# A change to a kernel

A Trainium2 kernel in raw Bass. Each change is traced through the code before it is run; then its result is given, and at the end why.

## The inputs

From the reference program:

~~~python
D_MODEL = 2048
BATCH = 1
SEQ = 512
DEPTH = 1
DEC_BATCH = 1
DEC_SEQ = 64
PAST_LEN = 512
CHUNK = 64
LEFT_CHUNKS = 8
ATT_WINDOW = LEFT_CHUNKS * CHUNK
BAND = ATT_WINDOW + CHUNK
D_ATT = D_MODEL // 2
D_SSM = D_MODEL - D_ATT
HEAD_DIM = 64
N_ATT_HEADS = D_ATT // HEAD_DIM
REL_CLIP = 2 * CHUNK
SSM_GROUP = 16
N_SSM_GROUPS = D_SSM // SSM_GROUP
SSM_STATE = 64
PEER_HEADS = 8
PEER_TOPK = 16
N_KEYS = 128
N_EXPERTS = N_KEYS * N_KEYS
PEER_DKEY = 256
PEER_DHALF = PEER_DKEY // 2
PEER_BLOCK = 128
DN_ALPHA = (2.0 * DEPTH) ** 0.25
DN_BETA = (8.0 * DEPTH) ** -0.25
LN_EPS = 1e-5
RMS_EPS = 1e-6
kernel_name = 'hybrid_stream_encoder_chunkattn_s5_peer_step'
~~~

The reference program's inputs, by name, type and shape:

~~~text
x_prompt: float32 [1, 512, 2048]
x_sample: float32 [1, 64, 2048]
cache_attn_k: float32 [1, 1, 512, 16, 64]
cache_attn_v: float32 [1, 1, 512, 16, 64]
state_ssm_re: float32 [1, 1, 64, 64]
state_ssm_im: float32 [1, 1, 64, 64]
w_in: float32 [1, 2048, 4096]
rel_bias: float32 [1, 16, 257]
norm_attn_g: float32 [1, 1024]
ssm_a_re: float32 [1, 64, 64]
ssm_a_im: float32 [1, 64, 64]
ssm_log_dt: float32 [1, 64]
ssm_b_re: float32 [1, 64, 64, 16]
ssm_b_im: float32 [1, 64, 64, 16]
ssm_c_re: float32 [1, 64, 16, 64]
ssm_c_im: float32 [1, 64, 16, 64]
ssm_d: float32 [1, 64, 16]
ssm_glu_w: float32 [1, 64, 16, 16]
ssm_glu_b: float32 [1, 64, 16]
norm_ssm_g: float32 [1, 1024]
w_out: float32 [1, 2048, 2048]
ln1_g: float32 [1, 2048]
ln1_b: float32 [1, 2048]
peer_wq: float32 [1, 2048, 2048]
peer_keys: float32 [1, 8, 2, 128, 128]
peer_u: float32 [1, 16384, 2048]
peer_v: float32 [1, 16384, 2048]
ln2_g: float32 [1, 2048]
ln2_b: float32 [1, 2048]
~~~

## The kernel

This version passes the check below. Parts that the changes do not touch are left out, as marked.

~~~python
import math
from contextlib import ExitStack
import numpy as np
import concourse.bass as bass
from concourse import mybir
F32 = mybir.dt.float32
U32 = mybir.dt.uint32
ALU = mybir.AluOpType
ACT = mybir.ActivationFunctionType
AX = mybir.AxisListType
P = 128
D = 2048
KT = D // P
TP, TS = 512, 64
T = TP + TS
CH = 64
H, DH = 16, 64
NPAIR = H // 2
REL = 128
EXT = 6 * P
BW = TP + P
GRP, SG, SN = 64, 16, 64
SL = 8
GP = GRP // 2
NW = SL + 1
PH, TOPK, NKEY = 8, 16, 128
KK = PH * TOPK
NA = TS + P
NB = T - NA
CA, CB = NA // SL, NB // SL
CSMP = TS // SL
TILES = [(TS, P), (0, TS), (NA, P), (NA + P, P), (NA + 2 * P, P)]
STEPS = [KK, KK // 2, KK, KK, KK]
NT = len(TILES)
MIXCOL = [P, 0, NA, NA + P, NA + 2 * P]
NGA = 2
NGU = 3
D0 = TILES[NGU][0]
NSD = T - D0
EB = 128
EC = 16
EAHEAD = 32
NE = 2 * KK
ALPHA = 2.0 ** 0.25
LN_EPS, RMS_EPS = 1e-5, 1e-6
NEG = -1e30
LOWEST = -3.0e38
HIGHEST = 3.0e38
MAGIC = 12582912.0
# ... lines 50 to 52 left out
PI_IN = 3.1415925
W_U, W_Q, W_K, W_V, W_MIX, W_WQ = 0, 8, 16, 24, 32, 48
N_UA, N_VA, N_KA, N_QA = 0, 8, 16, 24
N_UB = [48, 49, 66, 67, 68, 69, 70, 71]
N_MA, N_WA = 32, 50
N_VB, N_KB, N_QB = 72, 80, 88
N_MB, N_WB = 96, 112
NSLAB = 128
DEALT = (0, 3, 6)
NDEALT = len(DEALT) * GP // 8
def dealt(g):
    return len(DEALT) * (g // 8) + DEALT.index(g % 8) if g % 8 in DEALT else None
def slab_weight(n):
    for first, w, count in ((N_UA, W_U, 8), (N_VA, W_V, 8), (N_KA, W_K, 8), (N_QA, W_Q, 8), (N_MA, W_MIX, 16), (N_WA, W_WQ, 16), (N_VB, W_V, 8),
                            (N_KB, W_K, 8), (N_QB, W_Q, 8), (N_MB, W_MIX, 16), (N_WB, W_WQ, 16)):
        if first <= n < first + count:
            return w + n - first
    return W_U + N_UB.index(n)
ROWS = ([("u", 0, s) for s in range(STEPS[0])] + [("u", 1, s) for s in range(STEPS[1])]
# ... lines 72 to 80 left out
NR = len(ROWS)
SLOT_FROM = [0, 0, TOPK, TOPK, STEPS[0] + 6, R_U2 + 16]
def ring():
    held = [None] * len(SLOT_FROM)
    turns = [0] * len(SLOT_FROM)
    out = []
    for i in range(NR):
        free = [j for j in range(len(SLOT_FROM)) if i >= SLOT_FROM[j]]
        j = min(free, key=lambda j: (-1 if held[j] is None else held[j], j))
        turns[j] += 1
        out.append((j, turns[j], held[j]))
        held[j] = i
    return out
PLACE = ring()
PARTS = [(0, 0, KK), (1, 0, KK // 2), (2, 0, KK // 2), (2, KK // 2, KK // 2)]
FIRST, LAST = [p[:2] for p in PARTS], [(t, lo + n) for t, lo, n in PARTS]
NACT = len(PARTS)
UNITS_A = [u for m in range(NPAIR) for u in ((m, 0, -1), (m, 0, 0), (m, 1, 0))]
UNITS_B = [(m, hh, j) for m in range(NPAIR) for j in (1, 2, 3) for hh in range(2)]
UNITS = UNITS_A + UNITS_B
NUA, NUB = len(UNITS_A), len(UNITS_B)
PER = {0: 3, 1: 6}
class Chain:
    def __init__(self, eng, sem):
        self.eng, self.sem, self.n = eng, sem, 0
    def __call__(self, ins):
        ins.then_inc(self.sem, 1)
        self.n += 1
        self.eng.wait_ge(self.sem, self.n)
    def zero(self):
        if self.n:
            self.eng.sem_clear(self.sem)
        self.n = 0
def build(nc, a, o):
    ctx = ExitStack()
    with ctx:
        sem = lambda name: ctx.enter_context(nc.semaphore(name))
        arena = ctx.enter_context(nc.sbuf_tensor("arena", [P, 53120], F32))
        low = ctx.enter_context(nc.psum_tensor("low", [P, 2048], F32))
        acc = ctx.enter_context(nc.psum_tensor("acc", [P, 2048], F32))
        L = [low[:, 512 * j:512 * j + 512] for j in range(4)]
        def at(off, n, parts=P):
            return arena[0:parts, off:off + n]
        CONST, GWO, FO, WO, KO, VO, VSO, XO = 0, 768, 1792, 6656, 10752, 15360, 18432, 19456
        H1, H2, H3, H4, H5, H6, H7, H8 = 25600, 28672, 31744, 34880, 35904, 38080, 42176, 44224
# ... lines 126 to 133 left out
        GW = at(GWO, 1024).rearrange("p (m n) -> p m n", m=8)
# ... lines 135 to 137 left out
        kT = at(KO, 8 * T).rearrange("p (m t) -> p m t", m=8)
        vA = at(VO, 8 * NA).rearrange("p (m t) -> p m t", m=8)
        vB = at(VO, 8 * NB).rearrange("p (m t) -> p m t", m=8)
        qA = at(46848, 8 * NA).rearrange("p (m t) -> p m t", m=8)
# ... lines 142 to 159 left out
        GT = [at(FO + 2208 + 256 * j, 256) for j in range(4)]
        KE = [at(FO + 3232 + 256 * j, 256, SG) for j in range(2)]
# ... lines 162 to 167 left out
        relb = at(KO, 257, H)
        ext = at(KO + 320, EXT, H)
        zer = at(KO + 1100, 896)
        tm = [at(49408 + 512 * i, 512).rearrange("p (g h) -> p g h", g=GP) for i in range(4)]
        VsP = at(VSO, 8 * P)
        VsS = at(48384, 8 * P)
        cK = [at(VO + 1536 + 512 * j, 512) for j in range(2)]
        cV = [at(50944 + 512 * j, 512).rearrange("p (k n) -> p k n", k=4) for j in range(2)]
        MbA = [at(H3 + 256 * j, 256).rearrange("p (h c) -> p h c", h=2) for j in range(2)]
        MbS = [at(H3 + 512 + T * j, T) for j in range(2)]
        dgA = [at(H3 + 2560 + 128 * j, 128) for j in range(2)]
        StA = [at(H6 + 576 * j, 576) for j in range(2)]
        PTA = [at(H2 + 1024 + 640 * j, 640) for j in range(2)]
        qS = at(FO + 3744, 8 * P).rearrange("p (m t) -> p m t", m=8)
        MbB = [at(XO + 1280 * j, 1280).rearrange("p (h c) -> p h c", h=2) for j in range(2)]
        dgB = [at(XO + 2560 + 128 * j, 128) for j in range(2)]
        StB = [at(XO + 2816 + 512 * j, 512) for j in range(2)]
        PTB = [at(XO + 3840 + 512 * j, 512) for j in range(2)]
        VsB = [at(XO + 4864 + 384 * j, 384) for j in range(2)]
        st = [at(XO + 5632 + 4 * j, 4) for j in range(2)]
        stA = [at(H3 + 2816 + 4 * j, 4) for j in range(2)]
        yA = at(49408, 8 * NA)
        tokA = at(50944, 8 * NA).rearrange("p (m t) -> p m t", m=8)
        gtA = at(H7, 8 * NA)
        sqA = at(39872, 8 * NA)
        rsA = [at(41408 + NA * j, NA) for j in range(2)]
        yB = at(H2, 8 * NB)
# ... lines 195 to 234 left out
        uscrA = nc.dram_tensor("u_scratch_a", [1024, SL, CA], F32).ap()
        uscrB = nc.dram_tensor("u_scratch_b", [1024, SL, CB], F32).ap()
        yscrA = nc.dram_tensor("y_scratch_a", [1024, SL, CA], F32).ap()
        yscrB = nc.dram_tensor("y_scratch_b", [1024, SL, CB], F32).ap()
        kext = nc.dram_tensor("kernel_scratch", [GRP, SG, 15 * SG], F32).ap()
        tscr = nc.dram_tensor("toeplitz_scratch", [GP, P, 2, P], F32).ap()
        cscr = nc.dram_tensor("c_scratch", [GP, P, 2, P], F32).ap()
        gscr = nc.dram_tensor("g_scratch", [GP, P, 2 * P], F32).ap()
        escr = nc.dram_tensor("distance_scratch", [H, EXT], F32).ap()
        mscr = nc.dram_tensor("bias_scratch", [H, P, BW], F32).ap()
        x1scr = nc.dram_tensor("x1_scratch", [NT, P, D], F32).ap()
        vscr = nc.dram_tensor("v_scratch", [2, P, D], F32).ap()
        ascr = nc.dram_tensor("expert_scratch", [EB * P * NSD, 1], F32).ap()
# ... lines 248 to 261 left out
        t_made = [sem(f"t_made{j}") for j in range(2)]
        h_ready = sem("h_ready")
        y_in = [sem(f"y_in{j}") for j in range(8)]
        y_done, y_out, y_stored, y_moved = (
            [sem(f"{n}_{g}") for g in "ab"] for n in ("y_done", "y_out", "y_stored", "y_moved"))
        kv_out, outs = sem("kv_out"), sem("outputs_stored")
        a_in = [sem(f"a_in{j}") for j in range(2)]
        vt_done, vt_out = sem("vt_done"), sem("vt_out")
        sc_done, mn_ready, ex_done, p_ready, pt_done, pt_out, o_done, o_out = (
            sem(n) for n in ("sc_done", "mn_ready", "ex_done", "p_ready", "pt_done", "pt_out", "o_done", "o_out"))
        gw_ready, yd_ready, gelu_done, gate_done, sig_done, gated = (
            sem(n) for n in ("gw_ready", "yd_ready", "gelu_done", "gate_done", "sig_done", "ssm_gated"))
        sq_ready, sq_used, rt_done, rs_used, cat_ready = (
# ... lines 275 to 297 left out
        def _(sp):
            def weights(first, count):
                for n in range(first, first + count):
                    if n >= 2:
                        sp.wait_ge(slab_done, n - 1)
                    sp.dma_start(wring[n % 2].rearrange("p k c -> p (k c)"), a["w"][slab_weight(n)]
                                 ).then_inc(w_in[n % 2], 16)
            def ca_store(g):
                sp.wait_ge(ca_built, g + 1)
                sp.dma_start(cscr[g], CAz[g % 4][:, :, SG:NW * SG]).then_inc(ca_stored[g % 4], 16)
            def gt_store(g):
                sp.wait_ge(gt_ready, g + 1)
                sp.dma_start(gscr[g], GT[g % 4]).then_inc(gt_stored[g % 4], 16)
            def y_tables(group, g):
                if g >= 8:
                    sp.wait_ge(y_done[group], g - 7)
                sp.wait_ge(t_made[g // 16], 16 * 16)
                sp.dma_start(Tt[g % 8].rearrange("p g n -> p (g n)"), tscr[g].rearrange("p g n -> p (g n)")
                             ).then_inc(y_in[g % 8], 16)
                sp.dma_start(CAy[g % 8], cscr[g]).then_inc(y_in[g % 8], 16)
            def pair_in(group, m):
                b = m % 2
                if m >= 2:
                    sp.wait_ge(o_done, (0, NUA)[group] + PER[group] * (m - 1))
                if group == 0:
                    sp.dma_start(cK[b], a["ck"][m]).then_inc(a_in[b], 16)
                    sp.dma_start(cV[b].rearrange("p k n -> p (k n)"), a["cv"][m]).then_inc(a_in[b], 16)
                    for hh in range(2):
                        sp.dma_start(MbS[b][64 * hh:64 * hh + 64], mscr[2 * m + hh, 0:TS, 0:T]).then_inc(a_in[b], 16)
                    sp.dma_start(MbA[b], mscr[2 * m:2 * m + 2].rearrange("h p c -> p h c")[:, :, TP:BW]
                                 ).then_inc(a_in[b], 16)
                else:
                    sp.dma_start(MbB[b], mscr[2 * m:2 * m + 2].rearrange("h p c -> p h c")).then_inc(a_in[b], 16)
            def tokens(t, xin):
                t0, n = TILES[t]
                for r0 in range(0, P, n):
                    sp.dma_start(xin[r0:r0 + n], a["x_tok"][t0:t0 + n, :]).then_inc(xt_in, 16)
# ... lines 335 to 356 left out
            weights(N_QA + 1, 1)
            sp.wait_ge(mscr_made, 16)
            for i in range(6):
                for g in range(8 + 4 * i, 12 + 4 * i):
                    y_tables(0, g)
                weights(N_QA + 2 + i, 1)
                if i < 2:
                    pair_in(0, i)
            sp.wait_ge(y_out[0], 2)
            for t in range(SL):
                sp.dma_start(yscrA.rearrange("(g h) s c -> s h g c", h=SG)[t],
                             U8A[t * SG:(t + 1) * SG]).then_inc(y_stored[0], 16)
            sp.wait_ge(slab_out, N_VA + 8)
            sp.dma_start(o["v_t"].rearrange("(m p) t -> p m t", p=P)[:, :, 0:NA], vA).then_inc(kv_out, 16)
            for m in range(2, NPAIR):
                pair_in(0, m)
            weights(N_MA, 2)
            sp.wait_ge(cat_ready, 2)
            sp.wait_ge(kv_out, 16)
            sp.dma_start(lngA, a["ln1_g"].partition_broadcast(P)).then_inc(ln_in, 16)
            sp.dma_start(lnbA, a["ln1_b"].partition_broadcast(P)).then_inc(ln_in, 16)
# ... lines 378 to 389 left out
            def g_table(g):
                if g >= 8:
                    sp.wait_ge(s_done, GP + g - 7)
                sp.dma_start(GTb[g % 8], gscr[g]).then_inc(g_in[g % 8], 16)
# ... lines 394 to 414 left out
            sp.wait_ge(slab_out, N_QB)
            sp.dma_start(o["k_t"].rearrange("(m p) t -> p m t", p=P), kT).then_inc(kv_out, 16)
            sp.dma_start(o["v_t"].rearrange("(m p) t -> p m t", p=P)[:, :, NA:T], vB).then_inc(kv_out, 16)
            sp.wait_ge(slab_done, N_QB + 8)
# ... lines 419 to 433 left out
            def experts_in(j):
                if j >= 4:
                    sp.wait_ge(ud_used, j - 3)
                sp.dma_start(ud[j % 4].rearrange("p k e -> p (k e)"), a["ut"][j]).then_inc(ud_in[j % 4], 16)
            def products_out(j):
                sp.wait_ge(a_out, j + 1)
                sp.dma_start(ascr.rearrange("(j p t) o -> j p (t o)", p=P, t=NSD)[j], astg[j % 4]
                             ).then_inc(a_st[j % 4], 16)
            def early_sums():
                sp.wait_ge(idx_ready, PH + NT - 1)
                sp.wait_ge(v_stored, 32)
                sp.dma_start(x1f[0], x1scr[0]).then_inc(early_in, 16)
                sp.dma_start(vsum[0], vscr[0]).then_inc(early_in, 16)
                sp.dma_start(x1f[1][0:TS], x1scr[1, 0:TS, :]).then_inc(early_in, 16)
                sp.dma_start(vsum[1][0:TS], vscr[1, 0:TS, :]).then_inc(early_in, 16)
                sp.dma_start(vsum[2][0:TS], vscr[1, TS:P, :]).then_inc(early_in, 16)
            for j in range(EB):
                experts_in(j)
# ... lines 452 to 469 left out
        def _(pool):
# ... lines 471 to 479 left out
            shifted = bass.AP(tensor=escr.tensor, offset=P - 1, ap=[[EXT, H], [-1, P], [1, BW]])
            def toeplitz(hf):
                pairs = slice(GP // 2 * hf, GP // 2 * hf + GP // 2)
                for b in range(2):
                    pool.wait_ge(ke_stored[b], 16 * 8 * (hf + 1))
                for k in range(SL):
                    for g2 in range(2):
                        pool.dma_start(tscr.rearrange("a (k h) g n -> g k h a n", k=SL)[g2, k][:, pairs, :],
                                       kext.rearrange("(a g) h n -> g h a n", g=2)[g2, :, pairs, k * SG:k * SG + P]
                                       ).then_inc(t_made[hf], 16)
            pool.wait_ge(tables, 1)
            for g in range(GP):
# ... lines 492 to 533 left out
            def e_products(e):
                q = e // EC
                if e % EC == 0 and q >= 4:
                    pool.wait_ge(act_ready, NACT + q - 3)
                pool.indirect_dma_start(
                    out=dots[:, 3 * KK + e:3 * KK + e + 1], out_offset=None, in_=ascr,
                    in_offset=bass.IndirectOffsetOnAxis(ap=idxe[:, e:e + 1], axis=0)).then_inc(e_got[q % 4], 16)
            def sum_store(k):
                pool.wait_ge(staged, k + 1)
                pool.dma_start(vscr[k], vstage).then_inc(v_stored, 16)
# ... lines 544 to 560 left out
        def _(act):
# ... lines 562 to 577 left out
            nc.scalar.activation(cosv, tb, ACT.Sin).then_inc(trig, 1)
            def out_of(n, dst, src, scale=None):
                act.wait_ge(slab_done, n + 1)
                if scale is None:
                    nc.scalar.copy(dst, src).then_inc(slab_out, 1)
                else:
                    nc.scalar.activation(dst, src, ACT.Copy, scale=scale).then_inc(slab_out, 1)
            def u_out(n, m, dst, width):
                out_of(n, dst[:, m], L[n % 2][:, 0:width].rearrange("p (c s) -> p s c", s=SL))
            def u_store(group, uP, uscr, count):
                act.wait_ge(slab_out, count)
                act.dma_start(uscr.rearrange("(m p) s c -> p m (s c)", p=P),
                              uP.rearrange("p m s c -> p m (s c)")).then_inc(u_stored[group], 16)
            def u_move(group, uscr, U8):
                act.wait_ge(u_stored[group], 16)
                for k in range(SL):
                    act.dma_start(U8[k * SG:(k + 1) * SG],
                                  uscr.rearrange("(g h) s c -> s h g c", h=SG)[SL - 1 - k]).then_inc(u_moved[group], 16)
            for m in range(8):
                u_out(N_UA + m, m, uPA, NA)
            u_store(0, uPA, uscrA, 8)
            def g_out(g):
                act.wait_ge(gtr, g + 1)
                if g >= 4:
                    act.wait_ge(s_done, g - 3)
                    act.wait_ge(gt_stored[g % 4], 16 * (g // 4))
                nc.scalar.copy(GT[g % 4], gtp[g % 2]).then_inc(gt_ready, 1)
            def state_out(g):
                act.wait_ge(s_done, g + 1)
                nc.scalar.copy(HsA[:, :, g, 1:CA + 1],
                               L[2 + g % 2][:, 0:2 * CA].rearrange("p (r c) -> p r c", r=2)
                               ).then_inc(s_out, 1)
# ... lines 610 to 633 left out
            nc.scalar.copy(VsP, acc[:, 0:1024])
            nc.scalar.copy(VsS[0:TS], acc[0:TS, 1024:2048]).then_inc(vt_out, 1)
            for i in range(5, 8):
                k_last(i)
            def q_out(i):
                n = N_QA + i
                act.wait_ge(slab_done, n + 1)
                for hh in range(2):
                    h64 = slice(64 * hh, 64 * hh + 64)
                    nc.scalar.activation(qS[h64, i, h64], L[n % 2][h64, 0:TS], ACT.Copy, scale=DH ** -0.5)
                nc.scalar.activation(qA[:, i], L[n % 2][:, 0:NA], ACT.Copy, scale=DH ** -0.5).then_inc(slab_out, 1)
            act.wait_ge(zero_done, 2)
            for b in range(2):
# ... lines 647 to 652 left out
                                             "p (g c) -> p g c", c=CA))
                ins.then_inc(y_out[0], 1)
                q_out(4 * b + 3)
            def exp(u):
                b = u < NUA
                rows, keys = shape(u)
                S, stat = (StB, StA)[b][u % 2], (st, stA)[b][u % 2]
                act.wait_ge(mn_ready, u + 1)
                nc.scalar.activation(S[0:rows, 0:keys], S[0:rows, 0:keys], ACT.Exp, bias=stat[0:rows, 0:1],
                                     scale=-1.0, accum_out=stat[0:rows, 1:2]).then_inc(ex_done, 1)
            def shape(u):
                j = UNITS[u][2]
                return (P, T) if j < 0 else (P, P * (j + 1))
            def p_out(u):
                rows, keys = shape(u)
                PT = (PTB, PTA)[u < NUA][u % 2]
                act.wait_ge(pt_done, u + 1)
                if u >= 2:
                    act.wait_ge(o_done, u - 1)
                if keys == T:
                    nc.scalar.copy(PT[:, 0:TP], L[2])
                    nc.scalar.copy(PT[0:TS, TP:TP + P], L[1][0:TS, 0:P]).then_inc(pt_out, 1)
                else:
                    nc.scalar.copy(PT[:, 0:keys], L[2][:, 0:keys]).then_inc(pt_out, 1)
            def o_copy(group, m):
                act.wait_ge(o_done, (0, NUA)[group] + PER[group] * (m + 1))
                if group == 0:
                    src = L[(3, 0)[m % 2]]
                    for hh in range(2):
                        h64 = slice(64 * hh, 64 * hh + 64)
                        nc.scalar.copy(qA[h64, m, 0:TS], src[h64, h64])
                    nc.scalar.copy(qA[:, m, TS:NA], src[:, P:2 * P]).then_inc(o_out, 1)
                else:
                    nc.scalar.copy(qB[:, m, :], L[3][:, 0:NB]).then_inc(o_out, 1)
            exp(0)
            for u in range(NUA):
                if u + 1 < NUA:
                    exp(u + 1)
                p_out(u)
                if u % 3 == 0 and u:
                    o_copy(0, u // 3 - 1)
            o_copy(0, NPAIR - 1)
            act.wait_ge(consts_in, 16 * 8)
            act.wait_ge(o_out, NPAIR)
            nc.scalar.activation(sqA, qA.rearrange("p m t -> p (m t)"), ACT.Square).then_inc(sq_ready, 1)
            act.wait_ge(yd_ready, 1)
            nc.scalar.activation(yA, yA, ACT.Gelu).then_inc(gelu_done, 1)
# ... lines 700 to 710 left out
            def slabs_out(first, count, dst, width):
                for i in range(count):
                    out_of(first + i, dst[:, i, :], L[(first + i) % 2][:, 0:width])
            def ln1_stats(t):
                act.wait_ge(var_ready, t + 1)
                nc.scalar.activation(lnr[:, 0:1], bna[:, 1:2], ACT.Sqrt, bias=eps_ln).then_inc(sd_ready, 1)
            def ln1_out(t):
                t0, n = TILES[t]
                ab, base, banks = (catA, 0, L[2:4]) if t < NGA else (catB, NA, L[0:2])
                for c in range(4):
                    act.wait_ge(x1t_done, 4 * t + c + 1)
                    nc.scalar.copy(half(ab, c)[:, :, t0 - base:t0 - base + n],
                                   banks[c % 2].rearrange("p (q t) -> p q t", q=4)[:, :, 0:n]).then_inc(x1t_out, 1)
                act.dma_start(x1scr[t], x1s[t]).then_inc(x1_stored, 16)
            def scores(t):
                src = acc if t < NGA else low
                if t == NGA:
                    act.wait_ge(x1_stored, 16 * NT)
                for c in range(4):
                    act.wait_ge(score_done, 4 * t + (4 if t == 1 else c + 1))
                    ins = nc.scalar.copy(scored[t][:, 512 * c:512 * c + 512], src[:, 512 * c:512 * c + 512])
                ins.then_inc(score_out, 1)
            def gates(t):
                act.wait_ge(gx, t + 1)
                nc.scalar.activation(rowg[t], rowg[t], ACT.Exp).then_inc(ge, 1)
            def activated(k):
                t, lo, n = PARTS[k]
                act.wait_ge(dots_ready, k + 1)
                if k:
                    act.wait_ge(wts_ready, min(k, NGU))
                nc.scalar.activation(gl[:, lo:lo + n], dots[:, t * KK + lo:t * KK + lo + n], ACT.Gelu
                                     ).then_inc(act_ready, 1)
            def chunk(q):
                act.wait_ge(e_got[q % 4], 16 * EC * (q // 4 + 1))
                act.wait_ge(wts_ready, max(NACT, NACT + q - 7))
                nc.scalar.activation(gl[:, EC * (q % 8):EC * (q % 8) + EC],
                                     dots[:, 3 * KK + EC * q:3 * KK + EC * q + EC], ACT.Gelu).then_inc(act_ready, 1)
            def products(lo, hi_):
                for j in range(lo, hi_):
                    act.wait_ge(ud_used, j + 1)
                    if j >= 4:
                        act.wait_ge(a_st[j % 4], 16 * (j // 4))
                    nc.scalar.copy(astg[j % 4], L[j % 4][:, 0:NSD]).then_inc(a_out, 1)
            def ln2(k, t):
                n = TILES[t][1]
                act.wait_ge(var2, k + 1)
                nc.scalar.activation(lnr[0:n, 0:1], bna[0:n, 1:2], ACT.Sqrt, bias=eps_ln[0:n]).then_inc(sd2, 1)
            def mixed_a(first):
                for i in range(16):
                    act.wait_ge(slab_done, first + i + 1)
                    src = L[(first + i) % 2]
                    nc.scalar.copy(mixA[:, i, 0:TS], src[:, 0:TS])
                    nc.scalar.copy(mixA[:, i, TS:TS + NA], src[:, 0:NA]).then_inc(slab_out, 1)
            def even_out(t):
                act.wait_ge(used, R_V3 + KK * (t - NGU) + KK - 1)
                nc.scalar.copy(x1f[t], acc[:, :]).then_inc(halved, 1)
            mixed_a(N_MA)
            ln1_stats(0)
# ... lines 769 to 776 left out
            act.wait_ge(score_out, 2)
            nc.scalar.copy(acc[:, :], x1s[0]).then_inc(placed, 1)
            for q in range(2, 8):
                u_out(N_UB[q], q, uPB, NB)
# ... lines 781 to 828 left out
            def v_out(m):
                act.wait_ge(vt_done, m + 2)
                if m >= 2:
                    act.wait_ge(o_done, NUA + 6 * (m - 1))
                nc.scalar.copy(VsB[m % 2], L[2][:, 0:NB]).then_inc(vt_out, 1)
            v_out(0)
# ... lines 835 to 848 left out
            o_copy(1, NPAIR - 1)
            act.wait_ge(o_out, 2 * NPAIR)
            for m in range(8):
                act.wait_ge(sq_used, 10 + max(m - 1, 0))
# ... lines 853 to 897 left out
        def _(dve):
# ... lines 899 to 945 left out
            def times(dr, di, ar, ai, br, bi):
                link(tt(ta, ar, br, ALU.mult))
                link(tt(tb, ai, bi, ALU.mult))
                link(tt(dr, ta, tb, ALU.subtract))
                link(tt(ta, ar, bi, ALU.mult))
                link(tt(tb, ai, br, ALU.mult))
                link(tt(di, ta, tb, ALU.add))
# ... lines 953 to 960 left out
            def g_build(g):
                wv = lambda t: t[:, g, 0:SL].unsqueeze(1).unsqueeze(3).to_broadcast([P, 2, SL, SG])
                bv = lambda t: t[:, :, g, :].unsqueeze(2).to_broadcast([P, 2, SL, SG])
                if g >= 2:
                    dve.wait_ge(k_done, g - 1)
                tt(tD[0], wv(Wr), bv(BrBi), ALU.mult)
                link(tt(tD[1], wv(Wi), bv(NBiBr), ALU.mult))
                link(tt(Gb[g % 2], tD[0], tD[1], ALU.add))
                dve.sem_inc(g_built, 1)
                link.zero()
# ... lines 971 to 993 left out
            def carried(Hs, b):
                full = [P, 2, GP, 8]
                sP, sQ = (scan[q].rearrange("p (r g k) -> p r g k", r=2, g=GP) for q in range(2))
                e = Hs[:, :, :, 8 * b:8 * b + 1].to_broadcast(full)
                dst = Hs[:, :, :, 8 * b + 1:8 * b + 9]
                link(tt(sP, e, Mp[:, 0].unsqueeze(1).to_broadcast(full), ALU.mult))
                link(tt(sQ, e, Mp[:, 1].unsqueeze(1).to_broadcast(full), ALU.mult))
                link(tt(dst, dst, sP, ALU.add))
                link(tt(dst[:, 0], dst[:, 0], sQ[:, 1], ALU.subtract))
                link(tt(dst[:, 1], dst[:, 1], sQ[:, 0], ALU.add))
# ... lines 1004 to 1019 left out
                         glw[:, m, :].unsqueeze(1).to_broadcast([P, 8, SG]),
                         blk.rearrange("p (g k) -> p g k", g=8), ALU.mult)
            ins.then_inc(gw_ready, 1)
            def front(u):
                m, hh, j = UNITS[u]
                A = u < NUA
                b = m % 2
                Mb = (MbB, MbA)[A][b]
                S, stat = (StB, StA)[A][u % 2], (st, stA)[A][u % 2]
                if u in (0, NUA) or UNITS[u - 1][0] != m:
                    dve.wait_ge(a_in[b], 80 * (m // 2 + 1) if A else 80 * 4 + 16 * (m // 2 + 1))
                    link(nc.vector.memset(Mb[0:CH, :, P - CH:P] if A else Mb[0:CH, :, BW - CH:BW], NEG))
                dve.wait_ge(sc_done, u + 1)
                if u >= 2:
                    dve.wait_ge(pt_done, u - 1)
                if j < 0:
                    rows, keys, bias = P, T, MbS[b]
                elif j == 0:
                    rows, keys, bias = P, P, Mb[:, hh, :]
                else:
                    rows, keys, bias = P, P * (j + 1), Mb[:, hh, TP - P * j:BW]
                src = acc[0:rows, 1024 * (u % 2):1024 * (u % 2) + keys] if A else L[u % 2][:, 0:keys]
                nc.vector.tensor_tensor_reduce(S[0:rows, 0:keys], src, bias, -1.0, HIGHEST, ALU.add, ALU.min,
                                               accum_out=stat[0:rows, 0:1]).then_inc(mn_ready, 1)
            def back(u):
                A = u < NUA
                rows = P
                stat, dg = (st, stA)[A][u % 2], (dgB, dgA)[A][u % 2]
                dve.wait_ge(ex_done, u + 1)
                link(nc.vector.reciprocal(stat[0:rows, 2:3], stat[0:rows, 1:2]))
                ts_(dg[0:rows, 0:rows], ident[0:rows, 0:rows], stat[0:rows, 2:3], None, ALU.mult).then_inc(p_ready, 1)
            front(0)
            for u in range(NUA):
                if u + 1 < NUA:
                    front(u + 1)
                back(u)
                if u == 16:
                    dve.wait_ge(y_moved[0], 16)
                    for m in range(8):
                        ym = yA[:, NA * m:NA * m + NA]
                        ins = stt(ym, uPA[:, m].rearrange("p s c -> p (s c)"), dvec[:, m:m + 1], ym, ALU.mult, ALU.add)
# ... lines 1061 to 1075 left out
            ins.then_inc(cat_ready, 1)
            def ln1(t, xin, xhat, lng, lnb, src, between):
                n = TILES[t][1]
                dve.wait_ge(xt_in, 16 * (1, 3, 6, 6, 6)[t])
                dve.wait_ge(ln_in, 32 if t < NGA else 64)
                dve.wait_ge(mt_done, t + 1)
                stt(xhat, xin, ALPHA, src[:, :], ALU.mult, ALU.add).then_inc(res_ready, 1)
                dve.wait_ge(res_ready, t + 1)
                if t == 0:
# ... lines 1085 to 1098 left out
            def top16(v, ix, x, x2):
                link(nc.vector.max(v[:, 0:8], x))
                link(nc.vector.max_index(ix[:, 0:8], v[:, 0:8], x))
                link(nc.vector.match_replace(x2, v[:, 0:8], x, LOWEST))
                link(nc.vector.max(v[:, 8:16], x2))
                link(nc.vector.max_index(ix[:, 8:16], v[:, 8:16], x2))
            def head(t, h):
                for c in range(2):
                    top16(hv[:, 16 * c:16 * c + 16], hi[:, 16 * c:16 * c + 16],
                          scored[t][:, 256 * h + P * c:256 * h + P * c + P], sh2[:, P * c:P * c + P])
                link(nc.vector.tensor_copy(i12[:, :, h, :], hi.rearrange("p (c k) -> p c k", c=2)))
                cd = cand.rearrange("p (a b) -> p a b", a=TOPK)
                link(tt(cd, hv[:, 0:16].unsqueeze(2).to_broadcast([P, TOPK, TOPK]),
                        hv[:, 16:32].unsqueeze(1).to_broadcast([P, TOPK, TOPK]), ALU.add))
                top16(topv[:, h, :], topp[:, 16 * h:16 * h + 16], cand, cand2)
                link.zero()
# ... lines 1115 to 1143 left out
            def logits(t):
                tt(rowg[t].rearrange("p (h k) -> p h k", h=PH), topv, topv[:, :, 0:1].to_broadcast([P, PH, TOPK]),
                   ALU.subtract).then_inc(gx, 1)
                dve.wait_ge(gx, t + 1)
# ... lines 1148 to 1164 left out
            def gate(t):
                rv = rowg[t].rearrange("p (h k) -> p h k", h=PH)
                dve.wait_ge(ge, t + 1)
                link(nc.vector.reduce_sum(hs8, rv, AX.X))
                link(nc.vector.reciprocal(hs8, hs8))
                link(tt(wts[:, t * KK:(t + 1) * KK].rearrange("p (h k) -> p h k", h=PH), rv,
                        hs8.unsqueeze(2).to_broadcast([P, PH, TOPK]), ALU.mult))
                if STEPS[t] < KK:
                    link(nc.vector.tensor_copy(wts[TS:P, t * KK:t * KK + STEPS[t]],
                                               wts[TS:P, t * KK + STEPS[t]:(t + 1) * KK]))
                link.zero()
            def weighted(k):
                t, lo, n = PARTS[k]
                dve.wait_ge(act_ready, k + 1)
                wv_ = wts[:, t * KK + lo:t * KK + lo + n]
                link(tt(wv_, wv_, gl[:, lo:lo + n], ALU.mult))
                dve.sem_inc(wts_ready, 1)
            def weighted_chunk(q):
                dve.wait_ge(act_ready, NACT + q + 1)
                wv_ = wts[:, 3 * KK + EC * q:3 * KK + EC * q + EC]
                link(tt(wv_, wv_, gl[:, EC * (q % 8):EC * (q % 8) + EC], ALU.mult))
                dve.sem_inc(wts_ready, 1)
            def place(t, src):
                link(nc.vector.tensor_copy(acc[:, :], src))
                dve.sem_inc(placed, 1)
# ... lines 1190 to 1238 left out
            def rows(n=1):
                for _ in range(n):
                    at_row[0] += 1
                    one_row(next(order))
            def rows_to(i):
                rows(i - at_row[0])
# ... lines 1245 to 1376 left out
        def _(pe):
            mm = nc.tensor.matmul
            def slab(n, rhs, width, between=None):
                pe.wait_ge(w_in[n % 2], 16 * (n // 2 + 1))
                if n >= 2:
                    pe.wait_ge(slab_out, n - 1)
                for k in range(KT):
                    ins = mm(L[n % 2][:, 0:width], wring[n % 2][:, k, :], rhs(k), start=k == 0, stop=k == KT - 1)
                    if k == KT - 1:
                        ins.then_inc(slab_done, 1)
                    elif between:
                        between(k)
# ... lines 1389 to 1393 left out
            def g_turn(g):
                pe.wait_ge(g_built, g + 1)
                if g >= 2:
                    pe.wait_ge(gt_ready, g - 1)
                for r in range(2):
                    ins = nc.tensor.transpose(gtp[g % 2][:, P * r:P * r + P],
                                              Gb[g % 2][:, r].rearrange("p k h -> p (k h)"), ident)
                ins.then_inc(gtr, 1)
            hf = lambda g2: slice(64 * g2, 64 * g2 + 64)
            def state_in(g):
                pe.wait_ge(gt_ready, g + 1)
                pe.wait_ge(u_moved[0], 16 * SL)
                if g >= 2:
                    pe.wait_ge(s_out, g - 1)
                for r in range(2):
                    for g2 in range(2):
                        ins = mm(L[2 + g % 2][hf(g2), CA * r:CA * r + CA], GT[g % 4][:, P * r + 64 * g2:P * r + 64 * g2 + 64],
                                 U8A[:, 2 * g + g2, :], start=True, stop=True)
                ins.then_inc(s_done, 1)
# ... lines 1413 to 1442 left out
            pe.wait_ge(h_ready, 1)
            def y_pair(group, g, dst, U8, Hs, width):
                pe.wait_ge(y_in[g % 8], 32 * (g // 8 + 1 + 4 * group))
                for g2 in range(2):
                    d = dst[g2]
                    mm(d, Tt[g % 8][:, g2, :], U8[:, 2 * g + g2, :], start=True, stop=False)
                    for r in range(2):
                        ins = mm(d, CAy[g % 8][hf(g2), r, :], Hs[hf(g2), r, g, 0:width], start=False, stop=r == 1)
                ins.then_inc(y_done[group], 1)
            def y_first(g):
                c0 = 512 * (g // 16) + CA * (g % 16)
                y_pair(0, g, [acc[:, 1024 * g2 + c0:1024 * g2 + c0 + CA] for g2 in range(2)], U8A, HsA, CA)
            def four(first):
                def between(k):
                    if k % 4 == 0:
                        y_first(first + k // 4)
                return between
            for i in range(8):
                slab(N_QA + i, xa, NA, four(4 * i))
            pe.wait_ge(y_out[0], 2)
            def score(u):
                m, hh, j = UNITS[u]
                A = u < NUA
                b = m % 2
                if u in (0, NUA) or UNITS[u - 1][0] != m:
                    pe.wait_ge(a_in[b], 80 * (m // 2 + 1) if A else 80 * 4 + 16 * (m // 2 + 1))
                if u >= 2:
                    pe.wait_ge(mn_ready, u - 1)
                if j < 0:
                    sc = acc[:, 1024 * (u % 2):1024 * (u % 2) + T]
                    mm(sc[:, 0:TP], qS[:, m, :], cK[b], start=True, stop=True)
                    ins = mm(sc[:, TP:T], qS[:, m, :], kT[:, m, 0:TS], start=True, stop=True)
                elif j == 0:
                    ins = mm(acc[:, 1024 * (u % 2):1024 * (u % 2) + P], qA[hf(hh), m, TS:NA], kT[hf(hh), m, TS:NA],
                             start=True, stop=True)
                else:
                    n = P * (j + 1)
                    ins = mm(L[u % 2][:, 0:n], qB[hf(hh), m, P * (j - 1):P * j], kT[hf(hh), m, TS:TS + n],
                             start=True, stop=True)
                ins.then_inc(sc_done, 1)
            def turn(u):
                j = UNITS[u][2]
                S, dg = ((StB, StA)[u < NUA][u % 2], (dgB, dgA)[u < NUA][u % 2])
                pe.wait_ge(p_ready, u + 1)
                if u:
                    pe.wait_ge(pt_out, u)
                if j < 0:
                    for k in range(4):
                        mm(L[2][:, P * k:P * k + P], S[:, P * k:P * k + P], dg, start=True, stop=True)
                    ins = mm(L[1][0:TS, 0:P], S[:, TP:T], dg, start=True, stop=True)
                else:
                    for k in range(j + 1):
                        ins = mm(L[2][:, P * k:P * k + P], S[:, P * k:P * k + P], dg, start=True, stop=True)
                ins.then_inc(pt_done, 1)
            def values(u):
                m, hh, j = UNITS[u]
                A = u < NUA
                b = m % 2
                PT = (PTB, PTA)[A][u % 2]
                pe.wait_ge(pt_out, u + 1)
                if u in (0, NUA) or UNITS[u - 1][0] != m:
                    pair = m if A else NPAIR + m
                    if A and m >= 2:
                        pe.wait_ge(o_out, m - 1)
                    if not A:
                        pe.wait_ge(o_out, pair)
                        pe.wait_ge(vt_out, m + 2)
                own = P * m + 64 * hh
                if j < 0:
                    d = L[(3, 0)[m % 2]][:, 0:P]
                    for k in range(4):
                        mm(d, cV[b][:, k, :], PT[:, P * k:P * k + P], start=k == 0, stop=False)
                    ins = mm(d, VsS[0:TS, own:own + P], PT[0:TS, TP:TP + P], start=False, stop=True)
                else:
                    d = L[(3, 0)[m % 2]][hf(hh), P:2 * P] if A else L[3][hf(hh), P * (j - 1):P * j]
                    for k in range(j + 1):
                        vs = VsP[:, own:own + 64] if k == 0 else VsB[b][:, P * (k - 1) + 64 * hh:P * (k - 1) + 64 * hh + 64]
                        ins = mm(d, vs, PT[:, P * k:P * k + P], start=k == 0, stop=k == j)
                ins.then_inc(o_done, 1)
            pe.wait_ge(slab_out, N_QA + 8)
            score(0)
            score(1)
            for u in range(NUA):
                if u + 2 < NUA:
                    score(u + 2)
                turn(u)
                if u:
                    values(u - 1)
            values(NUA - 1)
            pe.wait_ge(gw_ready, 1)
            pe.wait_ge(pt_out, NUA)
            pe.wait_ge(mn_ready, NUA)
            pe.wait_ge(o_out, NPAIR)
            pe.wait_ge(sq_ready, 1)
            for m in range(8):
# ... lines 1538 to 1548 left out
            def residual(t, mix, base, dst):
                c0 = MIXCOL[t] - base
                for f in range(KT):
                    ins = nc.tensor.transpose(dst[:, P * f:P * f + P], mix[:, f, c0:c0 + P], ident)
                ins.then_inc(mt_done, 1)
            def turned(t, banks):
                pe.wait_ge(x1_ready, t + 1)
                for c in range(4):
                    if 4 * t + c >= 2:
                        pe.wait_ge(x1t_out, 4 * t + c - 1)
                    for q in range(4):
                        f = 4 * c + q
                        ins = nc.tensor.transpose(banks[c % 2][:, P * q:P * q + P], x1s[t][:, P * f:P * f + P], ident)
                    ins.then_inc(x1t_done, 1)
            def scores(t, qp, base, keys, dst):
                c0 = MIXCOL[t] - base
                if t:
                    pe.wait_ge(score_out, t)
                for c in range(4):
                    for q in range(4):
                        ins = mm(dst[:, 512 * c + P * q:512 * c + P * q + P], qp[:, 4 * c + q, c0:c0 + P],
                                 keys[:, P * (4 * c + q):P * (4 * c + q) + P], start=True, stop=True)
                    ins.then_inc(score_done, 1)
# ... lines 1572 to 1597 left out
            def s_pair(g):
                b = g // 4
                if g % 4 == 0 and b >= 2:
                    pe.wait_ge(s_out, GP + b - 1)
                pe.wait_ge(g_in[g % 8], 16 * (g // 8 + 1))
                for r in range(2):
                    for g2 in range(2):
                        c0 = 2 * CB * (g % 4) + CB * r
                        ins = mm(L[2 + b % 2][hf(g2), c0:c0 + CB],
                                 GTb[g % 8][:, P * r + 64 * g2:P * r + 64 * g2 + 64], U8B[:, 2 * g + g2, :],
                                 start=True, stop=True)
                ins.then_inc(s_done, 1)
            def y_second(g):
                if g % 8 == 0 and g:
                    pe.wait_ge(y_out[1], g // 8)
                c0 = 1024 + CB * (g % 8)
                y_pair(1, g, [low[:, c0 + 512 * g2:c0 + 512 * g2 + CB] for g2 in range(2)], U8B, HsB, CB)
            def eight(pair, first):
                def between(k):
                    if k % 2 == 0:
                        pair(first + k // 2)
                return between
# ... lines 1620 to 1637 left out
            def squares(first):
                for m in range(8):
                    pe.wait_ge(sq_ready, first + m + 1)
                    mm(L[2][:, 0:NB], ones, sqB[m % 2], start=m == 0, stop=m == 7).then_inc(sq_used, 1)
            squares(2)
            pe.wait_ge(rt_done, 3)
            pe.wait_ge(slab_out, N_QB + 8)
            def v_turn(m):
                if m:
                    pe.wait_ge(pt_out, NUA + 6 * m)
                for k in range(3):
                    ins = nc.tensor.transpose(L[2][:, P * k:P * k + P], vB[:, m, P * k:P * k + P], ident)
                ins.then_inc(vt_done, 1)
# ... lines 1651 to 1695 left out
_INS = ["x_a", "x_b", "x_tok", "w", "a_re", "a_im", "log_dt", "h0_re", "h0_im", "b_re", "b_im", "c_re", "c_im",
        "rel_bias", "ident", "block", "iota", "ssm_d", "glu_b", "g_attn", "g_ssm", "glu_w", "ck", "cv",
        "ln1_g", "ln1_b", "ln2_g", "ln2_b", "keys_t", "peer_u", "peer_v", "ut", "tok_off"]
_OUTS = {"y": (T, D), "k_t": (1024, T), "v_t": (1024, T), "h": (P, 128)}
# ... lines 1700 to 1730 left out
def kernel(**inputs):
# ... lines 1732 to 1736 left out
    for name in _INS:
        x = np.ascontiguousarray(laid[name])
        arrays[f"in_{name}"] = x
        a[name] = nc.dram_tensor(f"in_{name}", x.shape, mybir.dt.from_np(x.dtype), kind="ExternalInput").ap()
    for name, shape in _OUTS.items():
        o[name] = nc.dram_tensor(f"out_{name}", shape, F32, kind="ExternalOutput").ap()
# ... lines 1743 to 1752 left out
~~~

## The check

Each version is built for the chip and then run in the instruction-level simulator with its race detector on. The run must end, and the outputs must be finite and agree with the reference within bounds. A version can fail by a data race, a semaphore race, a deadlock, NaN or inf, wrong values, a read of memory that it has not written, or a refusal by the build. The simulator fills memory that was never written with NaN and refuses most reads of bytes that still belong to an earlier tile.

## Change 1, to the kernel above

~~~diff
--- before.py
+++ after.py
@@ -100,6 +100,8 @@
 UNITS = UNITS_A + UNITS_B
 NUA, NUB = len(UNITS_A), len(UNITS_B)
 PER = {0: 3, 1: 6}
+def lane_of(u):
+    return u % 3 if u < NUA else u % 2
 class Chain:
     def __init__(self, eng, sem):
         self.eng, self.sem, self.n = eng, sem, 0
@@ -175,8 +177,8 @@
         cV = [at(50944 + 512 * j, 512).rearrange("p (k n) -> p k n", k=4) for j in range(2)]
         MbA = [at(H3 + 256 * j, 256).rearrange("p (h c) -> p h c", h=2) for j in range(2)]
         MbS = [at(H3 + 512 + T * j, T) for j in range(2)]
-        dgA = [at(H3 + 2560 + 128 * j, 128) for j in range(2)]
-        StA = [at(H6 + 576 * j, 576) for j in range(2)]
+        dgA = [at(H3 + 2560 + 128 * j, 128) for j in range(3)]
+        StA = [at(H6 + 576 * j, 576) for j in range(3)]
         PTA = [at(H2 + 1024 + 640 * j, 640) for j in range(2)]
         qS = at(FO + 3744, 8 * P).rearrange("p (m t) -> p m t", m=8)
         MbB = [at(XO + 1280 * j, 1280).rearrange("p (h c) -> p h c", h=2) for j in range(2)]
@@ -185,7 +187,8 @@
         PTB = [at(XO + 3840 + 512 * j, 512) for j in range(2)]
         VsB = [at(XO + 4864 + 384 * j, 384) for j in range(2)]
         st = [at(XO + 5632 + 4 * j, 4) for j in range(2)]
-        stA = [at(H3 + 2816 + 4 * j, 4) for j in range(2)]
+        SCA = [0, 1024, 1536]
+        stA = [at(H3 + 2944 + 4 * j, 4) for j in range(3)]
         yA = at(49408, 8 * NA)
         tokA = at(50944, 8 * NA).rearrange("p (m t) -> p m t", m=8)
         gtA = at(H7, 8 * NA)
@@ -656,7 +659,7 @@
             def exp(u):
                 b = u < NUA
                 rows, keys = shape(u)
-                S, stat = (StB, StA)[b][u % 2], (st, stA)[b][u % 2]
+                S, stat = (StB, StA)[b][lane_of(u)], (st, stA)[b][lane_of(u)]
                 act.wait_ge(mn_ready, u + 1)
                 nc.scalar.activation(S[0:rows, 0:keys], S[0:rows, 0:keys], ACT.Exp, bias=stat[0:rows, 0:1],
                                      scale=-1.0, accum_out=stat[0:rows, 1:2]).then_inc(ex_done, 1)
@@ -685,9 +688,10 @@
                 else:
                     nc.scalar.copy(qB[:, m, :], L[3][:, 0:NB]).then_inc(o_out, 1)
             exp(0)
+            exp(1)
             for u in range(NUA):
-                if u + 1 < NUA:
-                    exp(u + 1)
+                if u + 2 < NUA:
+                    exp(u + 2)
                 p_out(u)
                 if u % 3 == 0 and u:
                     o_copy(0, u // 3 - 1)
@@ -1025,12 +1029,14 @@
                 A = u < NUA
                 b = m % 2
                 Mb = (MbB, MbA)[A][b]
-                S, stat = (StB, StA)[A][u % 2], (st, stA)[A][u % 2]
+                S, stat = (StB, StA)[A][lane_of(u)], (st, stA)[A][lane_of(u)]
                 if u in (0, NUA) or UNITS[u - 1][0] != m:
                     dve.wait_ge(a_in[b], 80 * (m // 2 + 1) if A else 80 * 4 + 16 * (m // 2 + 1))
                     link(nc.vector.memset(Mb[0:CH, :, P - CH:P] if A else Mb[0:CH, :, BW - CH:BW], NEG))
                 dve.wait_ge(sc_done, u + 1)
-                if u >= 2:
+                if A and u >= 3:
+                    dve.wait_ge(pt_done, u - 2)
+                elif not A:
                     dve.wait_ge(pt_done, u - 1)
                 if j < 0:
                     rows, keys, bias = P, T, MbS[b]
@@ -1038,20 +1044,21 @@
                     rows, keys, bias = P, P, Mb[:, hh, :]
                 else:
                     rows, keys, bias = P, P * (j + 1), Mb[:, hh, TP - P * j:BW]
-                src = acc[0:rows, 1024 * (u % 2):1024 * (u % 2) + keys] if A else L[u % 2][:, 0:keys]
+                src = acc[0:rows, SCA[u % 3]:SCA[u % 3] + keys] if A else L[u % 2][:, 0:keys]
                 nc.vector.tensor_tensor_reduce(S[0:rows, 0:keys], src, bias, -1.0, HIGHEST, ALU.add, ALU.min,
                                                accum_out=stat[0:rows, 0:1]).then_inc(mn_ready, 1)
             def back(u):
                 A = u < NUA
                 rows = P
-                stat, dg = (st, stA)[A][u % 2], (dgB, dgA)[A][u % 2]
+                stat, dg = (st, stA)[A][lane_of(u)], (dgB, dgA)[A][lane_of(u)]
                 dve.wait_ge(ex_done, u + 1)
                 link(nc.vector.reciprocal(stat[0:rows, 2:3], stat[0:rows, 1:2]))
                 ts_(dg[0:rows, 0:rows], ident[0:rows, 0:rows], stat[0:rows, 2:3], None, ALU.mult).then_inc(p_ready, 1)
             front(0)
+            front(1)
             for u in range(NUA):
-                if u + 1 < NUA:
-                    front(u + 1)
+                if u + 2 < NUA:
+                    front(u + 2)
                 back(u)
                 if u == 16:
                     dve.wait_ge(y_moved[0], 16)
@@ -1466,14 +1473,16 @@
                 b = m % 2
                 if u in (0, NUA) or UNITS[u - 1][0] != m:
                     pe.wait_ge(a_in[b], 80 * (m // 2 + 1) if A else 80 * 4 + 16 * (m // 2 + 1))
-                if u >= 2:
+                if A and u >= 3:
+                    pe.wait_ge(mn_ready, u - 2)
+                elif not A:
                     pe.wait_ge(mn_ready, u - 1)
                 if j < 0:
-                    sc = acc[:, 1024 * (u % 2):1024 * (u % 2) + T]
+                    sc = acc[:, 0:T]
                     mm(sc[:, 0:TP], qS[:, m, :], cK[b], start=True, stop=True)
                     ins = mm(sc[:, TP:T], qS[:, m, :], kT[:, m, 0:TS], start=True, stop=True)
                 elif j == 0:
-                    ins = mm(acc[:, 1024 * (u % 2):1024 * (u % 2) + P], qA[hf(hh), m, TS:NA], kT[hf(hh), m, TS:NA],
+                    ins = mm(acc[:, SCA[u % 3]:SCA[u % 3] + P], qA[hf(hh), m, TS:NA], kT[hf(hh), m, TS:NA],
                              start=True, stop=True)
                 else:
                     n = P * (j + 1)
@@ -1482,7 +1491,7 @@
                 ins.then_inc(sc_done, 1)
             def turn(u):
                 j = UNITS[u][2]
-                S, dg = ((StB, StA)[u < NUA][u % 2], (dgB, dgA)[u < NUA][u % 2])
+                S, dg = ((StB, StA)[u < NUA][lane_of(u)], (dgB, dgA)[u < NUA][lane_of(u)])
                 pe.wait_ge(p_ready, u + 1)
                 if u:
                     pe.wait_ge(pt_out, u)
@@ -1520,11 +1529,11 @@
                         ins = mm(d, vs, PT[:, P * k:P * k + P], start=k == 0, stop=k == j)
                 ins.then_inc(o_done, 1)
             pe.wait_ge(slab_out, N_QA + 8)
-            score(0)
-            score(1)
+            for u in range(3):
+                score(u)
             for u in range(NUA):
-                if u + 2 < NUA:
-                    score(u + 2)
+                if u + 3 < NUA:
+                    score(u + 3)
                 turn(u)
                 if u:
                     values(u - 1)
~~~

### Trace

1. The diff, hunk by hunk.
 - `lane_of(u)`: index u % 3 for group A units, u % 2 for group B.
 - `dgA`, `StA`: three SBUF buffers each instead of two.
 - `SCA = [0, 1024, 1536]`, with `stA` moved to `H3 + 2944` and made three long: PSUM `acc` columns and SBUF statistics.
 - `exp`: buffers by lane. The ACT loop runs two exps ahead.
 - `front`: buffers by lane, wait on `pt_done` now u - 2 for A, source column `SCA[u % 3]`.
 - `back`: `stat` and `dg` by lane. The DVE loop runs two fronts ahead.
 - `score`: wait on `mn_ready` now u - 2 for A, destination columns by `SCA`.
 - `turn`: `S` and `dg` by lane.
 - PE loop: three scores up front, then `score(u + 3)` at trip u.

2. Space for the new buffers. `StA` runs from H6 = 38080 to 38080 + 3*576 = 39808, below `sqA` at 39872. `dgA` runs from 31744 + 2560 = 34304 to 34688. `stA` starts at 31744 + 2944 = 34688 and ends at 34700, below H4 = 34880. `MbS` ends at H3 + 512 + 1152 = H3 + 1664. None of the printed group A buffers meet here. Some arena views are left out, so the bytes of `StA[2]` and `dgA[2]` cannot be checked against those.

3. PSUM banks of the scores. `UNITS_A` gives (m,0,-1), (m,0,0), (m,1,0), so u % 3 = 0 is always the 576-column unit and u % 3 = 1, 2 are 128-column units. Lane 0 takes `acc[:, 0:576]`: 512 columns in bank 0 and 64 in bank 1, written by two separate matmuls, each within one bank. Lane 1 takes 1024:1152 in bank 2, lane 2 takes 1536:1664 in bank 3. `sc = acc[:, 0:T]` agrees with `SCA[0]`. The lanes share no bank, so a DVE read of one lane beside a PE write of another meets no collision as the Trainium skill's PSUM page describes it.

4. Is `acc` free when `score(2)` now writes bank 3 up front? `y_first` fills all four banks, and `pe.wait_ge(y_out[0], 2)` precedes `score(0)`. That wait was already the guard for banks 0 to 2. The copies counted by `y_out[0]` are partly left out, but the `for b in range(2)` trips give exactly two increments, and both must have happened. Closed as far as the lines show.

5. Lane reuse. `score(u)` waits for `mn_ready` >= u - 2, so `front(u-3)`, the last reader of that lane's PSUM, is complete. `front(u)` waits for `pt_done` >= u - 2, so `turn(u-3)`, the last reader of `StA` and `dgA` in that lane, is complete. `exp(u-3)` and `back(u-3)` lie before it through `ex_done` and `p_ready`. For u = 3 that is `mn_ready` >= 1 and `pt_done` >= 1: unit 0 in both cases. Three lanes with distance three agree.

6. ACT and DVE run-ahead. At ACT trip 0: exp(0) and exp(1) are before the loop, then exp(2), then `p_out(0)`. exp(2) needs `mn_ready` 3, which is front(2), which needs `sc_done` 3, and the three initial scores give that. DVE trip 0 issues front(2), which has u < 3 and no `pt_done` wait, then back(0) with `ex_done` 1. DVE trip 1 issues front(3), needing `pt_done` 1 from turn(0). turn(0) needs only `p_ready` 1 and no `pt_out`. No cycle among these three engines for the first trips.

7. Group B indexing. NUA = 24 and `lane_of` returns u % 2 there, as before. `elif not A` in `front` and `score` covers u >= 24, the former `u >= 2` wait. Nothing in B alters.

8. The remaining guard of `score` is the input of a pair. Quoted: `pe.wait_ge(a_in[b], 80 * (m // 2 + 1) if A else ...)` at the first unit of each pair m. One `pair_in(0, m)` issues `cK`, `cV`, two `MbS` and `MbA`: 5 * 16 = 80. Pairs 0 and 1 fill `a_in[0]` and `a_in[1]` to 80. Pair 2 has b = 0, and its first unit, u = 6, needs 160. The B-side base 80*4 is exactly four group A pairs per buffer, so there is no surplus increment.

9. Who lets pair 2 in? SP: `if m >= 2: sp.wait_ge(o_done, (0, NUA)[group] + PER[group] * (m - 1))`. For group 0 and m = 2 this is `o_done` >= 3, that is units 0, 1 and 2 have all had `values`, since each `values(u)` ends in one `then_inc(o_done, 1)`. The purpose is buffer reuse: `cK[0]`, `cV[0]`, `MbS[0]` and `MbA[0]` still serve pair 0.

10. PE order by hand in the new loop.
 - before: score(0), score(1), score(2).
 - u = 0: score(3), turn(0).
 - u = 1: score(4), turn(1), values(0), so `o_done` reaches 1.
 - u = 2: score(5), turn(2), values(1), so `o_done` reaches 2.
 - u = 3: score(6) comes first, then turn(3), then values(2).
 score(3) has m = 1 and needs `a_in[1]` >= 80, which `pair_in(0, 1)` supplies with no `o_done` wait. score(6) needs `a_in[0]` >= 160, from `pair_in(0, 2)`, which needs `o_done` >= 3. The third increment is in values(2), behind score(6) in the same PE program.

11. Can anything else get past this? Is another `o_done` increment possible? Its waits read 3(m+1) in `o_copy(0, m)` and `NUA + ...` for B, which counts one per unit from zero, so an extra one would break those counts. Can PE pass the wait? `pe.wait_ge` sits in the PE stream ahead of score(6)'s matmuls, and the reordering that the Trainium skill's TensorE page describes is LDWEIGHTS pulled ahead of matmuls, with matmuls in program order. values(2) stays behind the wait.

12. The same sum in the old order: score(u + 2) put score(6) at trip 4, after trip 3 had issued values(2), so `o_done` could reach 3. That was the exact margin, and one trip of extra lookahead removes it. In general score(3m) now stands at trip 3m - 3, with values issued up to unit 3m - 5, giving `o_done` 3m - 4, while pair m demands 3m - 3. Short by one for every m >= 2, first at m = 2.

13. The other engines at that point. SP stands in `pair_in(0, 2)`. DVE reaches front(6) at trip 4 and waits on `a_in[0]` 160, or earlier on back(3)'s chain. ACT stops at an exp whose `mn_ready` cannot arrive. None of them can add to `o_done`. The cycle is PE wait on `a_in[0]`, SP wait on `o_done`, PE's own values(2).

14. Weighing. The lane arithmetic, banks and buffer reuse hold on the printed lines, and units 0 to 5 show no unordered access. A clash of `StA[2]` with an unseen view would be only a possibility. The stop at score(6) is certain on every schedule, so the forecast is a hang in group A attention, at the first reload of a pair buffer.

Verdict before the run: it deadlocks (chance of passing: 2 in 100).

### Result

The version deadlocked.

~~~text
DeadlockException: Deadlock detected!
simulate(): machine quiescent with 6 timeline(s) still parked — deadlock:
  Core 0: SP waits for PE, PE waits for SP.
  Core 0: SP is stuck at I-401 (DMACopy, kernel.py:326): o_done (Sem180) is 2 and must be >= 3. PE I-15113 (Matmult, kernel.py:1529) would add 1, but comes 9 instructions after I-15102, where PE is stuck; 69 more instructions would add to it.
  Core 0: PE is stuck at I-15102 (EventSemaphore, just before kernel.py:1482): a_in0 (Sem170) is 80 and must be >= 160. SP I-401 (DMACopy, kernel.py:326) would add 16, but SP is stuck at it; 18 more instructions would add to it.
  Core 0: DVE is stuck at I-8627 (Memset, kernel.py:1035): a_in0 (Sem170) is 80 and must be >= 160. SP I-401 (DMACopy, kernel.py:326) would add 16, but SP is stuck at it; 18 more instructions would add to it.
  Core 0: PL is stuck at I-1715 (EventSemaphore, just before kernel.py:533): idx_ready (Sem209) is 0 and must be >= 1. DVE I-8903 (EventSemaphore, just before kernel.py:114) would add 1, but comes 179 instructions after I-8627, where DVE is stuck; 11 more instructions would add to it.
  Core 0: ACT is stuck at I-6588 (EventSemaphore, just before kernel.py:676): pt_done (Sem178) is 3 and must be >= 4. PE I-15111 (Matmult, kernel.py:1501) would add 1, but comes 8 instructions after I-15102, where PE is stuck; 68 more instructions would add to it.
~~~

## Trying a fix

Steps 9 and 10 found this: PE parks before `score(6)` with `a_in0` at 80 of 160, SP with `o_done` at 2 of 3, the third increment being in `values(2)`. `score(u + 3)` must follow `values(u - 1)`; the single pair buffers per parity forbid earlier reloads.

~~~diff
--- before.py
+++ after.py
@@ -1533,9 +1533,9 @@
                 score(u)
             for u in range(NUA):
-                if u + 3 < NUA:
-                    score(u + 3)
                 turn(u)
                 if u:
                     values(u - 1)
+                if u + 3 < NUA:
+                    score(u + 3)
             values(NUA - 1)
             pe.wait_ge(gw_ready, 1)
~~~

At trip 3m - 3 `values(3m - 4)` now precedes `score(3m)`, so `o_done` reaches the 3m - 3 that pair m needs. `front(u + 2)` still finds its score, issued at trip u - 1 before `turn(u)`. Three lanes and both run-aheads remain. The deadlock may have hidden a clash of `StA[2]` or `dgA[2]` with a left-out view; units 2 and 5 used that lane without a reported race, so passing is likelier. Chance of passing: 83 in 100.

The patched version passed the check.

The run confirms that the changed order ends the deadlock; no chip ran the patched version. "must follow" holds only for a first unit of pairs 2 to 7; moving each `score(u + 3)` adds more order than needed and returns PE's sequence to that before the change. Three lanes and DVE's and ACT's run-ahead stay. "units 2 and 5" fits `StA[2]`; DVE stopped before `back(5)`, so only unit 2 had used `dgA[2]`.

## Why change 1 failed

The deciding rule comes from the code: each engine's program passes its waits in order, so a wait ahead of the increments that it needs through another engine never ends. Issuing `score(u + 2)` first in a trip kept each reload's last release ahead of the wait. The Trainium skill lists an unsatisfiable set of semaphore waits as a cause of kernel hangs, so a chip would hang too.

The trace in hindsight. Steps 9 to 12 decided it.

Step 13 is false in "ACT stops at an exp whose `mn_ready` cannot arrive". ACT's trip 3 runs `exp(5)` and then `p_out(3)`, which waits for `pt_done` >= 4. `turn(3)` stands behind `score(6)`, so ACT stops there at 3, before `exp(6)`. Of its two places for DVE, `front(6)` is confirmed.

Step 2 left unseen arena views open, and step 4 rested on partly left-out copies. The deadlocked run got only as far as `score(5)`, so it tested them only in part. The patched version keeps `StA`, `dgA` and `SCA` unaltered and passed the check.

To carry over. When a software-pipelined loop issues work one step further ahead, recount for each buffer reload how many release increments the same engine has issued before the consumer's wait; deepening only the score, statistics and `dgA` lanes left the pair's input buffers at two.
